# A change to a kernel

A Trainium2 kernel in raw Bass. Each change is traced through the code before it is run; then its result is given, and at the end why.

## The inputs

From the reference program:

~~~python
D_MODEL = 1024
BATCH = 1
SEQ = 256
DEPTH = 2
DEC_BATCH = 8
DEC_SEQ = 8
PAST_LEN = 256
PAGE_SIZE = 128
N_A_LAYERS = DEPTH // 2
N_B_LAYERS = DEPTH - N_A_LAYERS
A_HEADS = 8
A_DV = D_MODEL // A_HEADS
A_DK = A_DV // 2
A_HK = A_HEADS * A_DK
A_HV = A_HEADS * A_DV
A_PROJ = 2 * A_HK + 2 * A_HV + 2 * A_HEADS
MLSTM_CHUNK = 64
B_HEADS = 8
B_HD = D_MODEL // B_HEADS
B_HW = B_HEADS * B_HD
MOBA_BLOCK = 256
MOBA_TOPK = 3
PROMPT_Q_BLOCK = 16
D_FF = 2816
EPS = 1e-6
kernel_name = "yoco_mlstm_moba_macaron_step"
F32 = jnp.float32
_drawn_inputs = setup_inputs
def setup_inputs(seed: int = 0) -> dict:
    key = jax.random.key(seed)
    ks = jax.random.split(key, 24)
    n_pages = PAST_LEN // PAGE_SIZE
    n_pool = (DEC_BATCH * n_pages * 5) // 4
    nrm = jax.random.normal
    x_prompt = nrm(ks[0], (BATCH, SEQ, D_MODEL), F32)
    x_sample = nrm(ks[1], (DEC_BATCH, DEC_SEQ, D_MODEL), F32)
    state_c = 0.1 * nrm(ks[2], (N_A_LAYERS, DEC_BATCH, A_HEADS, A_DK, A_DV), F32)
    state_n = 0.1 * nrm(ks[3], (N_A_LAYERS, DEC_BATCH, A_HEADS, A_DK), F32)
    state_m = 0.5 * nrm(ks[4], (N_A_LAYERS, DEC_BATCH, A_HEADS), F32)
    cache_k = nrm(ks[5], (n_pool, PAGE_SIZE, B_HEADS, B_HD), F32)
    cache_v = nrm(ks[6], (n_pool, PAGE_SIZE, B_HEADS, B_HD), F32)
    page_table = jax.random.permutation(ks[7], n_pool)[:DEC_BATCH * n_pages].reshape(DEC_BATCH, n_pages).astype(jnp.int32)
    g_norm = 1.0 + 0.02 * nrm(ks[8], (DEPTH, 3, D_MODEL), F32)
    w_ffn_in = nrm(ks[9], (DEPTH, 2, D_MODEL, 2 * D_FF), F32) * D_MODEL ** -0.5
    w_ffn_out = nrm(ks[10], (DEPTH, 2, D_FF, D_MODEL), F32) * D_FF ** -0.5
    w_in_a = nrm(ks[11], (N_A_LAYERS, D_MODEL, A_PROJ), F32) * D_MODEL ** -0.5
    b_gate_a = jnp.concatenate([0.1 * nrm(ks[12], (N_A_LAYERS, A_HEADS), F32),
                                3.0 + 0.1 * nrm(ks[13], (N_A_LAYERS, A_HEADS), F32)], axis=-1)
    g_head_a = 1.0 + 0.02 * nrm(ks[14], (N_A_LAYERS, A_HV), F32)
    w_out_a = nrm(ks[15], (N_A_LAYERS, A_HV, D_MODEL), F32) * A_HV ** -0.5
    g_kv = 1.0 + 0.02 * nrm(ks[16], (D_MODEL,), F32)
    w_kv = nrm(ks[17], (D_MODEL, 2 * B_HW), F32) * D_MODEL ** -0.5
    w_q_b = nrm(ks[18], (N_B_LAYERS, D_MODEL, B_HW), F32) * D_MODEL ** -0.5
    w_out_b = nrm(ks[19], (N_B_LAYERS, B_HW, D_MODEL), F32) * B_HW ** -0.5
    g_final = 1.0 + 0.02 * nrm(ks[20], (D_MODEL,), F32)
    return {"x_prompt": x_prompt, "x_sample": x_sample, "state_c": state_c, "state_n": state_n,
            "state_m": state_m, "cache_k": cache_k, "cache_v": cache_v, "page_table": page_table,
            "g_norm": g_norm, "w_ffn_in": w_ffn_in, "w_ffn_out": w_ffn_out, "w_in_a": w_in_a,
            "b_gate_a": b_gate_a, "g_head_a": g_head_a, "w_out_a": w_out_a, "g_kv": g_kv,
            "w_kv": w_kv, "w_q_b": w_q_b, "w_out_b": w_out_b, "g_final": g_final}
def setup_inputs(seed=0):
    import zlib
    import numpy as np
    out = dict(_drawn_inputs(seed))
    spreads = {}
    factors = {'g_head_a': 5.491, 'g_kv': 8.074, 'g_final': 8.649}
    for name, (base, spread) in spreads.items():
        noise = np.random.default_rng([zlib.crc32(name.encode()), seed]).standard_normal(out[name].shape)
        drawn = base * np.exp(spread * noise) if base else spread * noise
        out[name] = __import__('jax').numpy.asarray(drawn.astype(out[name].dtype))
    for name, factor in factors.items():
        out[name] = (out[name] * factor).astype(out[name].dtype)
    return out
~~~

## The kernel

This version passes the check below. Parts that the changes do not touch are left out, as marked.

~~~python
from contextlib import ExitStack
import concourse.bass as bass
from concourse import mybir
D = 1024
KT = D // 128
TP, NB, TS = 256, 8, 8
NS = NB * TS
T = TP + NS
FF = 2816
FK = FF // 128
HALF = FK // 2
H = 8
DK, DV = 64, 128
HP = H // 2
PAST, PAGE = 256, 128
# ... lines 16 to 21 left out
QKV_UNITS, O_UNITS = 8, 4
C_ID, C_ONE, C_CAP, C_ND, C_NDS, C_BM, C_SL, C_B4 = 0, 128, 256, 704, 1088, 1376, 1384, 1392
C_COLS = 1396
QB, SLOT, RB = 4, 32, 160
R_HALF, R_MUL, R_NEG, R_DEL, R_M0 = 0, 256, 576, 896, 904
R_COLS = 1224
P_G, P_HEAD, P_BI, P_BF = 0, 64, 72, 73
P_COLS = 74
N_A0, N_A1, N_A2, N_KV, N_B0, N_B1, N_B2, N_FIN = range(8)
# ... lines 31 to 34 left out
        self.eng, self.sem, self.n = eng, sem, 0
# ... lines 36 to 39 left out
def trunk_program(nc, w_in, w_out, w_a, w_oa, w_kv, w_q, w_ob, w_gate, x_in, par_in, con_in, row_in,
# ... lines 41 to 46 left out
    with ctx:
        def sb(name, shape, dt=f32, where=ctx):
            return where.enter_context(nc.sbuf_tensor(name, shape, dt))
        def sem(name):
            return ctx.enter_context(nc.semaphore(name))
# ... lines 52 to 57 left out
        rms = sb("rms", [128, T])
        norm_room = sb("norm_room", [128, 4 * T])
        root, sqsum = norm_room[:, 0:T], norm_room[:, T:2 * T]
        sq = norm_room[:, 2 * T:4 * T].rearrange("p (s t) -> p s t", s=2)
# ... lines 62 to 72 left out
        par = sb("par", [128, P_COLS])
        wg = sb("wg", [128, KT, 40])
        epsc = sb("epsc", [128, 1])
        pages = sb("pages", [1, NB * NPG], i32)
        mhalf = sb("mhalf", [128, 3])
        rcol = sb("rcol", [128, 3])
        with ExitStack() as ov:
            with ExitStack() as own:
# ... lines 81 to 101 left out
                c0 = sb("c0", [128, 2, 4, DV + 1], f32, own)
                cn = sb("cn", [128, 4, DV + 1], f32, own)
# ... lines 104 to 124 left out
        ident, ones = con[:, C_ID:C_ID + 128], con[:, C_ONE:C_ONE + 128]
        spread_ident = ident.rearrange("p (a x) -> p a x", a=4)[:, :, 0:2 * TS]
        bank = [ctx.enter_context(nc.psum_tensor(f"bank{i}", [128, 512], f32)) for i in range(8)]
# ... lines 128 to 156 left out
        x_ready = sem("x_chunk_ready")
        hh_done = sem("h_hi_done")
        hl_done = sem("h_lo_done")
        sq_done = sem("squares_done")
        sum_done = sem("square_sum_done")
        ssq_done = sem("square_total_done")
        root_done = sem("root_done")
        rms_done = sem("rms_done")
        s_dve = sem("vector_steps")
# ... lines 166 to 172 stand in the diff
        gates_mm = sem("gates_multiplied")
        wgg_done = sem("gate_weights_scaled")
        abs_done = sem("gate_abs_done")
        ln_done = sem("gate_log_done")
        dm_done = sem("m0_minus_m_done")
        mt_done = sem("m_rows_done")
# ... lines 179 to 190 left out
        rcol_root = sem("token_roots_done")
        rcol_done = sem("token_factors_done")
# ... lines 193 to 210 left out
        c0_load = [sem("state_c_loaded0"), sem("state_c_loaded1")]
# ... lines 212 to 214 left out
        cn_done = sem("sample_state_done")
        cn_out = sem("sample_state_stored")
# ... lines 217 to 248 left out
        U_A = at; at += QKV_UNITS + O_UNITS
        U_OA = at; at += 4
# ... lines 251 to 260 left out
        V_LAST = (U_A + 3, U_A + 5, U_KV + 5, U_KV + 7)
        P_A = FK
        P_OA = P_A + 4
        P_KV = P_OA + FK
        P_Q = P_KV + 4 + FK
        P_OB = P_Q + 4
        P_FFN = [0, P_OA, P_KV + 4, P_OB]
# ... lines 268 to 273 stand in the diff
            return raw[:, 0, 512 * q:512 * q + 512].rearrange("p (c k x) -> p c k x", c=2, k=2)
        sq_room = k_all
        block = ctx.enter_context(nc.Block())
        def cached_at(r):
            return r - U_OB - 1 + EARLY if U_OB < r <= U_OB + RING_CACHE else None
        def unit_at(r):
            return r if r <= U_OB else r - RING_CACHE
# ... lines 281 to 289 left out
        def _(sp):
            def slot_free(r):
                before = r - RAW
                if before >= 0 and cached_at(before) is None:
                    sp.wait_ge(lo_done, unit_at(before) + 1)
                elif before >= 0:
                    sp.wait_ge(kv_used, cached_at(before) + 1)
            def load(r, src, w):
                slot_free(r)
                sp.dma_start(raw[:, r % RAW, 0:w], src).then_inc(loaded[r % RAW], 16)
            def ffn(f):
                base = raw_of(U_FFN[f])
                for k in range(RAW):
                    if f == 0 and k == 0:
                        for q in range(4):
                            sp.dma_start(raw[:, 0, 512 * q:512 * q + 512], w_in[0, 0][:, 512 * q:512 * q + 512]
                                         ).then_inc(w0_piece[q] if q < 3 else loaded[0], 16)
                            if q == 0:
                                sp.dma_start(par[:, :], par_in).then_inc(s_par, 16)
                            sp.dma_start(x[:, 2 * q:2 * q + 2, :], x_in[:, 2 * q:2 * q + 2, :]).then_inc(s_x[q], 16)
                        continue
                    if f == 0 and k == 1:
                        half = PAIR // 2
                        sp.dma_start(raw[:, 1, 0:half], w_in[0, 1][:, 0:half]).then_inc(w1_half, 16)
                        sp.dma_start(raw[:, 1, half:PAIR], w_in[0, 1][:, half:PAIR]).then_inc(loaded[1], 16)
                        continue
                    load(base + k, w_in[f, k], PAIR)
                    if f == 0 and k == 2:
                        sp.dma_start(con[:, :], con_in).then_inc(s_con, 16)
                        sp.dma_start(row[:, :], row_in).then_inc(s_con, 16)
                        sp.dma_start(wg[:, :, :], w_gate).then_inc(s_con, 16)
                        sp.dma_start(pages[:, :], pt_in).then_inc(s_pg, 16)
                with sp.Fori(0, (FK - RAW) // RAW) as i:
                    for j in range(RAW):
                        sp.wait_ge(lo_done, i * RAW + (U_FFN[f] + j + 1))
                        sp.dma_start(raw[:, (base + j) % RAW, 0:PAIR],
# ... lines 326 to 332 left out
            for k in range(QKV_UNITS + O_UNITS):
                load(U_A + k, w_a[k], PAIR)
            for k in range(4):
                load(U_OA + k, w_oa[k], PAIR)
# ... lines 337 to 343 left out
            sp.wait_ge(s_pg, 16)
            def page_of(c, j):
                at = NPG * (c % NB) + j
                page = sp.value_load(pages[0:1, at:at + 1], min_val=0, max_val=kc_in.shape[0] - 1)
                return (kc_in if c < NB else vc_in)[bass.ds(page, 1), :, :].rearrange("a p c -> p (a c)")
            def load_cache(c):
                r = raw_of_cache(c)
                slot_free(r)
                for j in range(NPG):
                    sp.dma_start(raw[:, r % RAW, j * 1024:j * 1024 + 1024], page_of(c, j)
                                 ).then_inc(loaded[r % RAW], 16)
            sp.wait_ge(unit_done, U_Q)
            def load_early(c, j):
                sp.dma_start(early_keys[c][j], page_of(c, j)).then_inc(early_loaded[c], 16)
            load_early(0, 0)
            load_early(0, 1)
            load_early(1, 0)
            load_cache(EARLY)
            sp.wait_ge(rms_done, 5)
            load_early(1, 1)
            for c in range(EARLY + 1, CACHE):
                load_cache(c)
# ... lines 366 to 375 stand in the diff
        @block.tensor
        def _(pe):
            def passes(out, wh, wl, mh, ml, first, last):
                pe.matmul(out, wh, mh, start=first, stop=False)
                pe.matmul(out, wh, ml, start=False, stop=False)
                return pe.matmul(out, wl, mh, start=False, stop=last)
            def chunk(out, s, c):
                for kt in range(KT):
                    mm = chunk_part(out, s, c, kt)
                return mm
# ... lines 386 to 389 left out
            def split_at_kt(count):
                return lambda kt: pe.wait_ge(hl_done, count + kt + 1)
            def pair_unit(n, p, n_at, p_at, h_wait=None, between=None, added=None, last_of_h=False):
                pe.wait_ge(lo_done, n + 1)
                if added:
                    pe.wait_ge(x_ready, added)
# ... lines 396 to 401 left out
                else:
                    for kt in range(KT):
# ... lines 404 to 407 left out
                        for c in range(2):
                            mm = chunk_part(bank[b + c][:, 0:T], n_at % 2, c, kt)
                        if last_of_h and kt < KT - 1:
                            mm.then_inc(h_free, 1)
                    mm.then_inc(unit_done, 1)
# ... lines 413 to 419 left out
            def total(j):
                if j == 0:
                    pe.wait_ge(sum_first, 1)
                    pe.wait_ge(s_con, 48)
                else:
                    pe.wait_ge(sum_done, KT * j)
                    pe.wait_ge(root_done, j)
                if j in (1, 3):
                    token_totals()
                pe.matmul(bank[6][:, 0:T], ones, sqsum[:, :], start=True, stop=True).then_inc(ssq_done, 1)
            def first_units():
# ... lines 431 to 433 left out
                for kt in range(KT):
# ... lines 435 to 439 left out
                    for c in range(2):
                        mm = chunk_part(bank[c][:, 0:T], 0, c, kt)
                mm.then_inc(unit_done, 1)
# ... lines 443 to 453 left out
            def ffn(f, h_wait, between, behind=None, values=0):
# ... lines 455 to 466 left out
                def out_chunk(m, m_at, wait_hidden):
                    out = bank[4 + m_at % 2][:, 0:T]
                    if m_at >= 2:
                        pe.wait_ge(x_ready, m + (XB[f] - 1))
                    for part in range(2):
                        pe.wait_ge(lo_done, m * 2 + (u + FK + part + 1))
                        s = (u + FK + part) % 2
                        for kt in range(HALF):
# ... lines 475 to 477 left out
                            mm = passes(out, w_hi[:, s, kt * 128:kt * 128 + 128],
                                        w_lo[:, s, kt * 128:kt * 128 + 128],
                                        f_hi[:, g, :], f_lo[:, g, :], g == 0, g == FK - 1)
                        mm.then_inc(unit_done, 1)
# ... lines 482 to 507 left out
            def value_unit(n, half, outs, last_of_h=False, sample_wait=None):
                pe.wait_ge(lo_done, n + 1)
                ks = range(4 * half, 4 * half + 4)
                if last_of_h and half:
                    for kt in ks:
                        for t in range(3):
                            mm = value_tile(n % 2, kt, t, outs[t])
                            if t < 2 and kt == KT - 1:
                                mm.then_inc(v_mm, 1)
                            if t == 1 and kt < KT - 1:
                                mm.then_inc(h_free, 1)
                else:
                    for t in range(3):
                        if t == 2 and sample_wait:
                            sample_wait()
                        for kt in ks:
                            mm = value_tile(n % 2, kt, t, outs[t])
# ... lines 525 to 530 left out
            def gates():
                total(1)
                pe.wait_ge(wgg_done, KT)
                for kt in range(KT):
                    mm = pe.matmul(bank[7][0:40, 0:T], wg[:, kt, :], x[:, kt, :],
                                   start=(kt == 0), stop=(kt == KT - 1))
                mm.then_inc(gates_mm, 1)
            def turn_rows():
# ... lines 539 to 543 left out
                for a in range(4):
                    at = TP + 2 * TS * a
                    mm = pe.matmul(bank[6][SLOT * a:SLOT * a + SLOT, 384:392], rows[:, at:at + SLOT],
# ... lines 547 to 549 left out
                for half in range(2):
                    mm = pe.matmul(bank[7][:, 0:32], row[:, R_HALF + 128 * half:R_HALF + 128 * half + 128],
# ... lines 552 to 554 left out
            def turn_keys(t):
# ... lines 556 to 560 left out
                for hp in range(HP):
                    mm = pe.transpose(bank[6 + t % 2][0:w, hp * 128:hp * 128 + 128],
# ... lines 563 to 582 left out
            def scores_of_two(h):
# ... lines 584 to 591 left out
                for keys, queries, at in ((slice(0, 128), slice(0, 256), 0), (slice(128, 256), slice(128, 256), 256),
                                          (slice(256, 384), slice(256, 320), 384)):
                    w = queries.stop - queries.start
                    for g in range(2):
                        r = slice(64 * g, 64 * g + 64)
                        mm = pe.matmul(score_bank[g][:, at:at + w], kT[r, hp, keys], qT[r, hp, queries],
                                       start=True, stop=True)
                mm.then_inc(head_s, 1)
            def head_outputs(h):
                W = DV + 1
# ... lines 602 to 616 left out
                for a in range(4):
                    at = 384 + 2 * TS * a
                    mm = pe.matmul(o[SLOT * a:SLOT * a + SLOT, 2 * W:3 * W], pmat[:, at:at + SLOT], v_tok[:, 2, h, :],
# ... lines 620 to 624 left out
                if h % 2 == 0:
                    for t in range(2):
                        for a in range(4):
                            pe.matmul(bank[2][32 * a:32 * a + 32, 0:DV + 1], kw[:, t, h * 64 + 32 * a:h * 64 + 32 * a + 32],
                                      v_tok[:, t, h + a // 2, :], start=(t == 0), stop=(t == 1),
                                      skip_group_check=True)
            def sample_states(h):
                pe.wait_ge(kwm_done, h + 1)
                for a in range(2):
                    for g in range(2):
                        r = slice(32 * g, 32 * g + 32)
                        mm = pe.matmul(state_part[2 * g + a], kwm[r, h % 2, 2 * a:2 * a + 2, :].rearrange("t b d -> t (b d)"),
# ... lines 637 to 689 left out
            units(U_KV, P_KV, 0, 1, h_wait=split_at_kt(4 * KT), between=lambda: total(3))
            pe.wait_ge(x_ready, 3 * KT)
            units(U_KV, P_KV, 1, 4)
            pe.wait_ge(hs_done, 4)
            pe.wait_ge(root_done, 4)
            pe.wait_ge(rcol_root, 2)
# ... lines 696 to 701 left out
            units(U_Q, P_Q, 0, 1, h_wait=split_at_kt(6 * KT), between=lambda: total(4))
# ... lines 703 to 709 left out
            def prompt_turn(h):
# ... lines 711 to 713 left out
                for i in range(3):
                    mm = pe.transpose(bank[6][:, i * 128:i * 128 + 128],
                                      pp[:, h % 2, i * 128:i * 128 + 128], ident)
                mm.then_inc(pr_t, 1)
# ... lines 718 to 729 left out
            def cache_scores(b):
# ... lines 731 to 735 left out
                for g in range(2):
                    out = bank[2 * g + b // 4]
                    if b < EARLY:
                        for j in range(NPG):
                            for k in range(QB):
                                c = (QB * g + k) * 128
                                mm = pe.matmul(out[SLOT * k:SLOT * k + SLOT, j * PAGE:j * PAGE + PAGE],
                                               q_spread[:, QB * g + k, b // 4, own], early_keys[b][j][:, c:c + 128],
                                               start=False, stop=(b % 4 == 3), skip_group_check=True)
                    else:
                        keys = raw[:, raw_of_cache(b) % RAW, :].rearrange("p (j h k) -> p j h k", j=NPG, h=H)
                        for k in range(QB):
                            mm = pe.matmul(out[SLOT * k:SLOT * k + SLOT, 0:PAST], q_spread[:, QB * g + k, b // 4, own],
                                           keys[:, :, QB * g + k, :], start=False, stop=(b % 4 == 3),
                                           skip_group_check=True)
                mm.then_inc(kv_used, 1)
            def turn_probs(i):
# ... lines 753 to 757 left out
                pe.transpose(bank[r][0:w, 256:384], ss[:, r, PAST + SLOT - w:PAST + SLOT], ident).then_inc(sm_t, 1)
            def cache_outputs(b):
# ... lines 760 to 770 left out
                for g in range(2):
                    r = 2 * g + q
                    for pg in range(NPG):
                        for k in range(QB):
                            v = pg * 1024 + (QB * g + k) * 128
                            mm = pe.matmul(outs[g][SLOT * k:SLOT * k + SLOT, :],
                                           p_spread[:, pg, r, k, own], raw[:, raw_at % RAW, v:v + 128],
                                           start=False, stop=(b % 4 == 3 and pg == 1), skip_group_check=True)
                    if g == 0 and b == NB - 1:
                        mm.then_inc(sm_og, 1)
                mm.then_inc(kv_used, 1)
            def turn_early_outputs():
                pe.wait_ge(sm_oc, 2)
                for g in range(2):
                    mm = pe.transpose(bank[4][:, g * 128:g * 128 + 128], o_rows[:, 2 * g, :], ident)
                mm.then_inc(sm_ot, 1)
            def turn_late_outputs(g):
# ... lines 788 to 793 left out
                pe.transpose(bank[5 - g][:, 0:128], o_rows[:, 2 * g + 1, :], ident).then_inc(sm_ot, 1)
            pe.wait_ge(pair_free, P_Q + 3)
            pe.wait_ge(x_ready, 4 * KT)
# ... lines 797 to 822 left out
                    if h == 5:
                        turn_early_outputs()
            turn_late_outputs(0)
            turn_late_outputs(1)
            prompt_outputs(H - 1)
            def attended_at_kt(kt):
                pe.wait_ge(pr_lo, kt + 1)
# ... lines 830 to 836 stand in the diff
            def split(n, n_at, r_val):
                for part in range(2):
                    split_half(n, n_at, r_val, part)
            def split_half(n, n_at, r_val, part):
                w = width(n_at) // 2
                if part == 0:
                    sc.wait_ge(loaded[raw_of(n_at) % RAW], r_val)
                    if n_at >= 2:
                        sc.wait_ge(unit_done, n - 1)
                sc.activation(w_hi[:, n_at % 2, part * w:part * w + w],
                              raw[:, raw_of(n_at) % RAW, part * w:part * w + w], ACT.Copy).then_inc(hi_done, 1)
# ... lines 848 to 850 left out
            def update(j, m, norm, xr):
                sc.wait_ge(*xr)
                if norm is not None:
                    h_split(m, norm)
                square(j, m)
            def square(j, m):
                c = KT * (j - 1) + m
                if c >= 2:
                    sc.wait_ge(sum_done, c - 1)
                sc.activation(sq[:, m % 2, :], x[:, m, :], ACT.Square).then_inc(sq_done, 1)
            def h_split(m, norm):
                sc.activation(h_hi[:, m, :], x[:, m, :], ACT.Copy,
                              scale=par[:, P_G + KT * norm + m:P_G + KT * norm + m + 1]).then_inc(hh_done, 1)
            def root_of(j):
                sc.wait_ge(ssq_done, j + 1)
                if j >= 1:
                    sc.wait_ge(rms_done, j)
                sc.activation(root[:, :], bank[6][:, 0:T], ACT.Sqrt, bias=epsc[:, 0:1], scale=1.0 / D
                              ).then_inc(root_done, 1)
                if j in (1, 3):
                    sc.activation(rcol[:, :], bank[6][:, 320:323], ACT.Sqrt, bias=epsc[:, 0:1], scale=1.0 / D
                                  ).then_inc(rcol_root, 1)
            def hidden(f, k, k_at):
# ... lines 874 to 879 left out
                sc.activation(dst, up[:, k_at % 2, :], ACT.Copy).then_inc(hid_hi, 1)
            def ffn(f, j_out, norm, post, xbase):
# ... lines 882 to 886 left out
                        split(i * 4 + n, n, i * 16 + loads_after(raw_of(n)))
                        hidden(f, i * 4 + (j - 1), j - 1)
                split_at(u + FK)
                hidden(f, FK - 2, FK - 2)
                split_at(u + FK + 1)
                hidden(f, FK - 1, FK - 1)
                split_at(u + FK + 2)
# ... lines 894 to 899 stand in the diff
            sc.wait_ge(s_par, 16)
            for q in range(4):
                if q < 3:
                    sc.wait_ge(w0_piece[q], 16)
                else:
                    sc.wait_ge(loaded[0], 16)
                sc.activation(piece(w_hi[:, 0, :], q), raw_piece(q), ACT.Copy
# ... lines 907 to 911 left out
            def first_post():
                half = PAIR // 2
                sc.wait_ge(w1_half, 16)
                sc.activation(w_hi[:, 1, 0:half], raw[:, 1, 0:half], ACT.Copy).then_inc(hi_done, 1)
                sc.wait_ge(loaded[1], 16)
                sc.activation(w_hi[:, 1, half:PAIR], raw[:, 1, half:PAIR], ACT.Copy).then_inc(hi_done, 1)
                for i in range(2):
                    sc.activation(sq_room[:, 4 * i:4 * i + 4, :], x[:, 4 * i:4 * i + 4, :], ACT.Square
# ... lines 920 to 922 left out
                root_of(0)
# ... lines 924 to 931 left out
                for i in range(2):
                    sc.activation(sel[32 * i:32 * i + 8, :, :],
                                  ident[0:8, 0:8].unsqueeze(2).to_broadcast([8, H, 128]), ACT.Copy).then_inc(sel_done, 1)
            ffn(0, 1, N_A1, first_post, 0)
            def gather_samples(count):
                sc.wait_ge(hl_done, count)
                for i, part in enumerate((h_hi, h_lo)):
                    sc.activation(hs[:, :, 64 * i:64 * i + 64], part[:, :, TP:T].bitcast(f32), ACT.Copy
                                  ).then_inc(hs_done, 1)
            def keep_prompt_values(i):
                sc.wait_ge(rcol_done, i // 2 + 1)
                for t in range(2):
                    sc.wait_ge(v_mm, 2 * i + t + 1)
                    sc.activation(v_tok[:, t, 4 * (i % 2):4 * (i % 2) + 4, 0:DV],
                                  V_BANKS[i][t].rearrange("p (h d) -> p h d", h=4), ACT.Copy,
                                  scale=rcol[:, t:t + 1]).then_inc(v_kept, 1)
            def lower_sample_values(i):
# ... lines 949 to 951 left out
                sc.activation(v_part, V_BANKS[i][2][64:128, :], ACT.Copy, scale=rcol[64:128, 2:3]).then_inc(v_half, 1)
            def tanh(c):
                sc.wait_ge(o_kept, c + 1)
                sc.activation(og[:, c, :], og[:, c, :], ACT.Tanh, scale=0.5).then_inc(tanh_done, 1)
# ... lines 956 to 962 left out
            sc.activation(fa[:, :], fa[:, :], ACT.Ln, bias=1.0).then_inc(ln_done, 1)
# ... lines 964 to 969 left out
            sc.activation(rows[96:104, 0:T], mt[:, :], ACT.Exp, scale=-1.0).then_inc(rows_b, 1)
# ... lines 971 to 973 left out
            sc.activation(neg_hl[0:8, :], neg[:, :], ACT.Copy).then_inc(neg_hi, 1)
# ... lines 975 to 985 left out
            sc.activation(cols[:, 2, 96:104], bank[6][:, 384:392], ACT.Copy).then_inc(cols_done, 1)
# ... lines 987 to 990 left out
            def decay(h):
                sc.wait_ge(d_done, h + 1)
                sc.wait_ge(qm_done, 2 * h + 2)
                sc.activation(dmat[:, 128:256], bank[4][:, 128:256], ACT.Exp, bias=cols[:, 0, h:h + 1]).then_inc(w_done, 1)
                for part in (slice(0, 128), slice(256, 448)):
                    sc.activation(dmat[:, part], dmat[:, part], ACT.Exp).then_inc(w_done, 1)
            def head_squares(h):
# ... lines 998 to 1000 left out
                sc.activation(den[:, :].unsqueeze(2),
                              bank[6][:, 0:3 * (DV + 1)].rearrange("p (t d) -> p t d", t=3)[:, :, DV:DV + 1],
                              ACT.Square).then_inc(ssq_h, 1)
                for t in range(3):
                    sc.activation(junk[:, t, :], bank[6][:, t * (DV + 1):t * (DV + 1) + DV], ACT.Square,
                                  accum_out=ssqh[:, t:t + 1]).then_inc(ssq_h, 1)
            def prompt_state(h):
# ... lines 1008 to 1010 left out
                sc.activation(cpn[:, :], bank[2][:, 0:DV + 1], ACT.Copy).then_inc(cp_done, 1)
            def head_scale(h):
# ... lines 1013 to 1015 left out
                for t in range(3):
                    sc.activation(ot[:, t, :], bank[6][:, t * (DV + 1):t * (DV + 1) + DV], ACT.Copy,
                                  scale=scl[:, t:t + 1]).then_inc(ot_done, 1)
            def z_split(h):
                sc.wait_ge(z_done, h + 1)
                sc.wait_ge(half_gain, 1)
                sc.activation(h_hi[:, h, :], og[:, h, :], ACT.Copy, scale=par[:, P_HEAD + h:P_HEAD + h + 1]
                              ).then_inc(hh_done, 1)
            decay(0)
            split_at(U_A + 9)
            tanh(0)
            for h in range(H):
# ... lines 1028 to 1030 left out
                if h + 1 < H:
                    decay(h + 1)
                    for k, part in HALVES.get(h, ()):
                        split_half(U_A + k, U_A + k, loads_after(U_A + k), part)
                    head_scale(h)
                    if h + 2 == H:
                        sc.wait_ge(unit_done, U_OA)
# ... lines 1038 to 1051 stand in the diff
                    update(2, 2 * k + c, None, (x_ready, KT + 2 * k + c + 1))
                if k < 2:
                    split_at(U_OA + 3 + k)
            def resplit(norm, n, x_last, stage):
                for m in range(KT):
                    if m < KT - 1:
                        sc.wait_ge(h_free, (KT - 1) * stage + m + 1)
                    else:
                        sc.wait_ge(unit_done, n + 1)
                    if m == KT - 2:
                        sc.wait_ge(x_ready, x_last)
                    h_split(m, norm)
            def after_oa():
                resplit(N_A2, U_OA + 3, 2 * KT, 0)
# ... lines 1066 to 1068 left out
                root_of(2)
                sc.wait_ge(s_out, 16)
                sc.wait_ge(cn_out, 16 * H)
# ... lines 1072 to 1074 left out
            update(3, KT - 1, N_KV, (x_ready, 3 * KT))
            root_of(3)
# ... lines 1077 to 1090 left out
            update(4, KT - 1, N_B1, (x_ready, 4 * KT))
# ... lines 1092 to 1102 left out
            def prompt_copy(h):
# ... lines 1104 to 1106 left out
                sc.activation(pt[:, h % 2, :], bank[6][:, 0:384], ACT.Copy).then_inc(pr_tc, 1)
            def prompt_hi(h):
                sc.wait_ge(pr_o, h + 1)
                sc.activation(h_hi[:, h, 0:TP], bank[7][:, 0:TP], ACT.Copy).then_inc(pr_hi, 1)
# ... lines 1111 to 1118 left out
            def early_hi():
                sc.wait_ge(sm_ot, 1)
                sc.activation(h_hi[:, :, TP:TP + SLOT], bank[4][:, 0:256].rearrange("p (h x) -> p h x", h=H),
                              ACT.Copy).then_inc(sm_hi, 1)
            def late_hi(g):
                sc.wait_ge(sm_ot, g + 2)
                sc.activation(h_hi[:, 4 * g:4 * g + 4, TP + SLOT:T],
                              bank[5 - g][:, 0:128].rearrange("p (h x) -> p h x", h=QB),
                              ACT.Copy).then_inc(sm_hi, 1)
# ... lines 1128 to 1151 left out
            for k in range(3):
                split_at(U_OB + 2 + k)
                for c in range(2):
                    update(5, 2 * k + c, None, (x_ready, 4 * KT + 2 * k + c + 1))
            def after_ob():
                resplit(N_B2, U_OB + 3, 5 * KT, 2)
                square(5, 6)
                square(5, 7)
# ... lines 1160 to 1167 stand in the diff
            def split(n, n_at):
                split_half(n, n_at, 0)
                split_half(n, n_at, 1)
            def split_half(n, n_at, part):
                w = width(n_at) // 2
                c = slice(part * w, part * w + w)
                ve.wait_ge(hi_done, n * 2 + (part + 1))
                ins = ve.tensor_tensor(w_lo[:, n_at % 2, c], raw[:, raw_of(n_at) % RAW, c],
                                       w_hi[:, n_at % 2, c].bitcast(f32), ALU.subtract)
                if part:
                    ins.then_inc(lo_done, 1)
# ... lines 1179 to 1181 left out
            def h_lo_of(m, norm, count):
                ve.wait_ge(hh_done, count)
                ve.scalar_tensor_tensor(out=h_lo[:, m, :], in0=x[:, m, :],
                                        scalar=par[:, P_G + KT * norm + m:P_G + KT * norm + m + 1],
                                        in1=h_hi[:, m, :].bitcast(f32), op0=ALU.mult, op1=ALU.subtract
                                        ).then_inc(hl_done, 1)
            def rms_of(j):
                ve.wait_ge(root_done, j + 1)
                ve.reciprocal(rms[:, :], root[:, :]).then_inc(rms_done, 1)
                if j in (1, 3):
                    ve.wait_ge(rcol_root, j // 2 + 1)
                    ve.reciprocal(rcol[:, :], rcol[:, :]).then_inc(rcol_done, 1)
                ve.wait_ge(rms_done, j + 1)
            def scaled(f, k, k_at, p):
                b = 4 if f == 0 and isinstance(k, int) and k == 2 else 2 * ((P_FFN[f] + k_at) % 2)
                ve.wait_ge(unit_done, k + (U_FFN[f] + 1))
                ve.tensor_tensor(gate[:, k_at % 2, :], bank[b][:, 0:T], rms[:, :], ALU.mult).then_inc(gate_ready, 1)
                ve.tensor_tensor(up[:, k_at % 2, :], bank[b + 1][:, 0:T], rms[:, :], ALU.mult).then_inc(pair_free, 1)
            def hidden(f, k, k_at):
# ... lines 1201 to 1203 left out
                ve.tensor_tensor(up[:, k_at % 2, :], up[:, k_at % 2, :], act[:, k_at % 2, :], ALU.mult
# ... lines 1205 to 1211 left out
            def add_out(f, m):
                ve.wait_ge(unit_done, U_FFN[f] + FK + 2 * m + 2)
                ve.scalar_tensor_tensor(out=x[:, m, :], in0=bank[4 + m % 2][:, 0:T], scalar=0.5,
                                        in1=x[:, m, :], op0=ALU.mult, op1=ALU.add).then_inc(x_ready, 1)
            def add_pair(u, p, k):
                ve.wait_ge(unit_done, u + k + 1)
                b = 2 * ((p + k) % 2)
                for c in range(2):
                    ve.tensor_tensor(x[:, 2 * k + c, :], bank[b + c][:, 0:T], x[:, 2 * k + c, :], ALU.add
                                     ).then_inc(x_ready, 1)
# ... lines 1222 to 1282 left out
            def project(k):
                b = 2 * ((P_A + k) % 2)
                ve.wait_ge(unit_done, U_A + k + 1)
# ... lines 1286 to 1294 left out
            def keep_sample_values(i):
                ve.wait_ge(unit_done, V_LAST[i] + 1)
                ve.wait_ge(v_half, i + 1)
                ve.wait_ge(rcol_done, i // 2 + 1)
                ve.scalar_tensor_tensor(out=v_tok[0:NS, 2, 4 * (i % 2):4 * (i % 2) + 4, 0:DV],
                                        in0=V_BANKS[i][2][0:NS, :].rearrange("p (h d) -> p h d", h=4),
                                        scalar=rcol[0:NS, 2:3], in1=v_part.rearrange("p (h d) -> p h d", h=4),
                                        op0=ALU.mult, op1=ALU.add).then_inc(v_sum, 1)
            def keep_gate(c):
                if c % 2:
                    ve.wait_ge(unit_done, U_A + QKV_UNITS + c // 2 + 1)
                else:
                    ve.wait_ge(o_even, c // 2 + 1)
                ve.tensor_tensor(og[:, c, :], bank[0][:, 0:T], rms[:, :], ALU.mult).then_inc(o_kept, 1)
# ... lines 1309 to 1317 left out
            ve.scalar_tensor_tensor(out=fa[:, :], in0=fz[:, :], scalar=-1.0, in1=fz[:, :],
                                    op0=ALU.mult, op1=ALU.max).then_inc(abs_done, 1)
# ... lines 1320 to 1383 left out
            def spread_queries(h):
                hp, r = h // 2, slice(64 * (h % 2), 64 * (h % 2) + 64)
                for half in range(2):
                    ve.tensor_tensor(
# ... lines 1388 to 1390 left out
                        ALU.mult).then_inc(qm_done, 1)
# ... lines 1392 to 1398 left out
            def weights(h):
                ve.wait_ge(head_s, h // 2 + 1)
                ve.wait_ge(w_done, 3 * h + 3)
                ve.tensor_tensor(pmat[:, 0:448], score_bank[h % 2][:, 0:448], dmat[:, :], ALU.mult).then_inc(p_done, 1)
            def variances(h):
                ve.wait_ge(ssq_h, 4 * h + 4)
                chain.link(ve.scalar_tensor_tensor(out=den[:, :].unsqueeze(2), in0=den[:, :].unsqueeze(2), scalar=EPS,
                                                   in1=least[:, :, h:h + 1], op0=ALU.mult, op1=ALU.max))
                ve.scalar_tensor_tensor(out=var[:, :], in0=ssqh[:, :], scalar=1.0 / DV, in1=den[:, :],
                                        op0=ALU.mult, op1=ALU.add).then_inc(s_in, 1)
            def states(h):
                ve.wait_ge(head_st, h + 1)
                ve.wait_ge(cp_done, h // 2 + 1)
                if h >= 1:
                    ve.wait_ge(cn_out, 16 * h)
                for a in range(4):
                    ins = ve.scalar_tensor_tensor(
                        out=cn[:, a, :], in0=c0[:, h % 2, a, :], scalar=acb[:, a, h:h + 1],
                        in1=state_part[a], op0=ALU.mult, op1=ALU.add)
                ins.then_inc(cn_done, 1)
            def gated(h):
                ve.wait_ge(ot_tr, h + 1)
                ve.wait_ge(tanh_done, h + 1)
                ve.scalar_tensor_tensor(out=og[:, h, :], in0=og[:, h, :], scalar=1.0, in1=bank[3][:, 0:T],
                                        op0=ALU.add, op1=ALU.mult).then_inc(z_done, 1)
            def z_split(h):
                ve.wait_ge(hh_done, 2 * KT + h + 1)
                ve.wait_ge(half_gain, 1)
                ve.scalar_tensor_tensor(out=h_lo[:, h, :], in0=og[:, h, :], scalar=par[:, P_HEAD + h:P_HEAD + h + 1],
                                        in1=h_hi[:, h, :].bitcast(f32), op0=ALU.mult, op1=ALU.subtract
                                        ).then_inc(hl_done, 1)
# ... lines 1430 to 1433 left out
            split_at(U_A + 9)
# ... lines 1435 to 1437 left out
            for h in range(H):
                if h + 1 < H:
                    decay(h + 1)
                    spread_queries(h + 1)
                ve.wait_ge(head_o, h + 1)
                if h + 1 < H:
# ... lines 1444 to 1454 stand in the diff
                    for k, part in HALVES.get(h, ()):
                        split_half(U_A + k, U_A + k, part)
                    keep_gate(h + 1)
                    if h + 2 == H:
                        z_split(0)
                    gated(h)
                    if h + 2 == H:
                        z_split(1)
                else:
# ... lines 1464 to 1472 stand in the diff
            split_at(U_OA + 3)
            add_pair(U_OA, P_OA, 2)
            split_at(U_OA + 4)
            def after_oa():
                for m in range(KT):
                    if m == KT - 2:
                        add_pair(U_OA, P_OA, 3)
                    h_lo_of(m, N_A2, 3 * KT + m + 1)
                split_at(U_FFN[1] + 1)
                rms_of(2)
                ve.wait_ge(s_out, 16)
                ve.wait_ge(cn_out, 16 * H)
                ve.wait_ge(cp_out_s, 16 * H // 2)
            ffn(1, N_KV, 4 * KT, after_oa)
            def kv_post(k):
                b = 2 * ((P_KV + k) % 2)
                ve.wait_ge(unit_done, U_KV + k + 1)
                for c in range(2):
                    ins = ve.tensor_tensor(k_all[:, 2 * k + c, :], bank[b + c][:, 0:T], rms[:, :], ALU.mult)
# ... lines 1492 to 1495 left out
            rms_of(3)
# ... lines 1497 to 1534 left out
            def prompt_bias(h):
# ... lines 1536 to 1538 left out
                ve.scalar_tensor_tensor(out=pp[:, h % 2, :], in0=con[:, C_ND:C_ND + 384], scalar=SLOPE[h],
                                        in1=bank[5][:, 0:384], op0=ALU.mult, op1=ALU.add).then_inc(pr_b, 1)
# ... lines 1541 to 1562 left out
            def spread_probs(i):
# ... lines 1564 to 1571 left out
                ve.reciprocal(sst[:, 2, r:r + 1], sst[:, 1, r:r + 1]).then_inc(sm_r, 1)
            def last_rows():
                ve.wait_ge(kv_used, 2 * NB)
                ve.wait_ge(sm_r, 4)
                ve.tensor_scalar(o_rows[:, 3, :], bank[2][:, 0:DV], sst[:, 2, 3:4], None, ALU.mult
# ... lines 1577 to 1607 left out
                split_at(U_OB + 2 + k)
            def after_ob():
                for m in range(KT):
                    if m == KT - 2:
                        add_pair(U_OB, P_OB, 3)
                    h_lo_of(m, N_B2, 7 * KT + m + 1)
                split_at(U_FFN[3] + 1)
# ... lines 1615 to 1629 stand in the diff
                        gp.wait_ge(ssq_done, j)
                        gp.tensor_copy(sqsum[:, :], sq[:, m % 2, :]).then_inc(sum_done, 1)
                    else:
                        gp.wait_ge(sum_done, c)
                        gp.tensor_tensor(sqsum[:, :], sqsum[:, :], sq[:, m % 2, :], ALU.add).then_inc(sum_done, 1)
            gp.memset(epsc[:, :], EPS).then_inc(s_set, 1)
            gp.memset(sel[:, :, :].bitcast(f32), 0.0).then_inc(sel_set, 1)
            gp.memset(mhalf[:, :], -0.5).then_inc(s_set, 1)
            gp.memset(v_tok[:, :, :, DV:DV + 1], 1.0).then_inc(s_set, 1)
            gp.memset(v_tok[:, 2, :, 0:DV], 0.0).then_inc(s_set, 1)
            gp.wait_ge(s_set, 4)
            add_squares(1)
            gp.wait_ge(unit_done, U_A)
            gp.memset(neg_hl[:, :].bitcast(f32), 0.0)
            gp.memset(rows[:, T:T + 2 * TS], 1.0)
            gp.memset(rows[:, 0:T], 0.0).then_inc(zero_done, 1)
            gp.memset(kT[:, :, T:384], 0.0).then_inc(zero_done, 1)
            gp.memset(cols[:, 2, :], 1.0).then_inc(zero_done, 1)
            gp.memset(pmat[:, 448:512], 0.0)
            gp.memset(qm[:, :, :, :], 0.0).then_inc(zero_done, 1)
            for h in range(2):
                gp.dma_start(c0[:, h, :, :], c0_in[h]).then_inc(c0_load[h], 16)
            gp.wait_ge(mo_done, 2)
            gp.dma_start(m_out, mo[:, :]).then_inc(s_out, 16)
# ... lines 1654 to 1666 stand in the diff
            gp.wait_ge(v_sum, 4)
            gp.dma_start(k_out, k_all[:, :, :]).then_inc(s_out, 16)
            gp.dma_start(v_out, v_tok[:, :, :, 0:DV]).then_inc(s_out, 16)
            add_squares(4)
            gp.wait_ge(unit_done, U_Q)
            gp.memset(q_spread[:, :, :, :], 0.0).then_inc(spread_set, 1)
# ... lines 1673 to 1679 stand in the diff
    p = np.arange(128)[:, None]
    con[:, C_ID:C_ID + 128] = np.eye(128)
    con[:, C_ONE:C_ONE + 128] = 1.0
    s, t = p, np.arange(256)[None, :]
    con[:, C_CAP:C_CAP + 256] = np.where(s <= t, 0.0, -BIG)
    con[:, C_CAP + 256:C_CAP + 384] = np.where(s <= t[:, :128], 0.0, -BIG)
# ... lines 1686 to 1706 left out
def _pair_units(w, first, second):
# ... lines 1708 to 1710 left out
    for u, (i, j) in enumerate(zip(first, second)):
# ... lines 1712 to 1721 left out
def kernel(**inputs):
# ... lines 1723 to 1735 left out
    par = np.zeros((128, P_COLS), np.float32)
# ... lines 1737 to 1746 left out
    c0 = np.empty((H, 2, DK, 4, DV + 1), np.float32)
    c0[..., 0:DV] = a["state_c"][0].reshape(4, 2, H, DK, DV).transpose(2, 1, 3, 0, 4)
    c0[..., DV] = a["state_n"][0].reshape(4, 2, H, DK).transpose(2, 1, 3, 0)
# ... lines 1750 to 1792 left out
~~~

## The check

Each version is built for the chip and then run in the instruction-level simulator with its race detector on. The run must end, and the outputs must be finite and agree with the reference within bounds. A version can fail by a data race, a semaphore race, a deadlock, NaN or inf, wrong values, a read of memory that it has not written, or a refusal by the build. The simulator fills memory that was never written with NaN and refuses most reads of bytes that still belong to an earlier tile.

## Change 1, to the kernel above

~~~diff
--- before.py
+++ after.py
@@ -166,7 +166,10 @@
         s_act = sem("scalar_steps")
         s_out = sem("outputs_stored")
         s_y = sem("y_stored")
-        y_done = sem("y_chunk_done")
+        y_done = sem("y_part_done")
+        y_gained = sem("y_chunk_times_gain")
+        y_factor = sem("y_factor_spread")
+        tok_first = sem("first_seven_token_totals")
         mo_done = sem("last_m_gathered")
         spread_set = sem("spread_zeros_set")
         cp_out_s = sem("prompt_state_stored")
@@ -268,6 +271,7 @@
         HALVES = {1: ((10, 0),), 2: ((10, 1),), 3: ((11, 0),), 4: ((11, 1),), 5: ((12, 0),), 6: ((12, 1),),
                   7: ((13, 0), (13, 1))}
         XB = [0, 2 * KT, 3 * KT, 5 * KT]
+        Y_PARTS = ((0, 2), (2, 4), (4, 6), (6, 7), (7, 8))
         def piece(t, q):
             return t.rearrange("p (c k x) -> p c k x", c=2, k=KT)[:, :, 2 * q:2 * q + 2, :]
         def raw_piece(q):
@@ -366,10 +370,10 @@
             for k in range(1, 4):
                 load(raw_of(U_OB + k), w_ob[k], PAIR)
             ffn(3)
-            for m in range(KT):
-                sp.wait_ge(y_done, m + 1)
-                sp.dma_start(y_out[:, m, :], x[:, m, :]).then_inc(s_y, 16)
-            sp.wait_ge(s_y, 16 * KT)
+            for i, (m, e) in enumerate(Y_PARTS):
+                sp.wait_ge(y_done, i + 1)
+                sp.dma_start(y_out[:, m:e, :], x[:, m:e, :]).then_inc(s_y, 16)
+            sp.wait_ge(s_y, 16 * len(Y_PARTS))
             sp.wait_ge(cn_out, 16 * H)
             sp.wait_ge(cp_out_s, 16 * H // 2)
             sp.wait_ge(s_out, 16 * 3)
@@ -830,7 +834,23 @@
                 pe.wait_ge(sm_lo, kt // 4 + 2)
             units_to_x(U_OB, P_OB, 4 * KT, 0, 4, attended_at_kt)
             ffn(3, split_at_kt(7 * KT), None, lambda: total(5))
-            total(6)
+            pe.wait_ge(sum_done, KT * 5 + 7)
+            pe.wait_ge(root_done, 6)
+            for t in range(3):
+                mm = pe.matmul(bank[6][:, 320 + t:321 + t], norm_room[:, T + 128 * t:T + 128 * t + 128], ones[:, 0:1],
+                               start=(t == 0), stop=False, skip_group_check=True)
+            mm.then_inc(tok_first, 1)
+            pe.wait_ge(sq_done, KT * 6)
+            for t in range(3):
+                mm = pe.matmul(bank[6][:, 320 + t:321 + t], norm_room[:, 2 * T + 128 * t:2 * T + 128 * t + 128],
+                               ones[:, 0:1], start=False, stop=True, skip_group_check=True)
+            mm.then_inc(ssq_done, 1)
+            pe.wait_ge(rcol_done, 3)
+            for t in range(3):
+                n = min(128, T - 128 * t)
+                mm = pe.matmul(bank[7][:, 128 * t:128 * t + n], rcol[0:n, t:t + 1].to_broadcast([n, 128]),
+                               ident[0:n, 0:n], start=True, stop=True)
+            mm.then_inc(y_factor, 1)
         @block.scalar
         def _(sc):
             chain = Chain(sc, s_act)
@@ -894,6 +914,9 @@
                 for m in range(1, KT):
                     split_at(u + FK + 2 * m + 1)
                     update(j_out, m - 1, norm, (x_ready, xbase + m))
+                    if f == 3 and m <= 6:
+                        sc.activation(x[:, m - 1, :], x[:, m - 1, :], ACT.Copy,
+                                      scale=par[:, P_G + KT * N_FIN + m - 1:P_G + KT * N_FIN + m]).then_inc(y_gained, 1)
                     split_at(u + FK + 2 * m + 2)
             sc.wait_ge(s_set, 1)
             sc.activation(root[:, 0:1], epsc[:, :], ACT.Sqrt)
@@ -1038,14 +1061,16 @@
                         z_split(0)
                         z_split(1)
                     tanh(h + 1)
+                    if h + 2 == H:
+                        z_split(2)
                 else:
-                    z_split(2)
-                    z_split(3)
+                    for g in range(3, 6):
+                        z_split(g)
                     head_scale(h)
-                    for g in range(4, H):
-                        z_split(g)
+                    z_split(6)
                     for k, part in HALVES.get(h, ()):
                         split_half(U_A + k, U_A + k, loads_after(U_A + k), part)
+                    z_split(7)
             split_at(U_OA + 2)
             for k in range(3):
                 for c in range(2):
@@ -1160,8 +1185,14 @@
                 split_at(U_FFN[3] + 1)
                 root_of(5)
             ffn(3, 6, None, after_ob, 5 * KT)
-            update(6, KT - 1, None, (x_ready, 6 * KT))
-            root_of(6)
+            sc.activation(rcol[:, 0:1], epsc[:, :], ACT.Sqrt)
+            sc.wait_ge(x_ready, 6 * KT)
+            sc.wait_ge(sum_done, KT * 5 + 7)
+            sc.wait_ge(tok_first, 1)
+            sc.activation(sq[:, 0, :], x[:, KT - 1, :], ACT.Square).then_inc(sq_done, 1)
+            sc.wait_ge(ssq_done, 7)
+            sc.activation(rcol[:, :], bank[6][:, 320:323], ACT.Sqrt, bias=epsc[:, 0:1], scale=1.0 / D
+                          ).then_inc(rcol_root, 1)
         @block.vector
         def _(ve):
             chain = Chain(ve, s_dve)
@@ -1444,11 +1475,12 @@
                     spread_keys(h + 1)
                 if h % 2 == 0:
                     weights(h + 1)
+                if h + 1 == H:
+                    z_split(2)
                 variances(h)
                 if h % 2 and h + 1 < H:
                     weights(h + 1)
                 if h + 1 == H:
-                    z_split(2)
                     z_split(3)
                 states(h)
                 if h + 1 < H:
@@ -1464,9 +1496,9 @@
                     for g in range(4, H - 1):
                         z_split(g)
                     gated(h)
+                    split_half(U_OA + 1, U_OA + 1, 0)
                     z_split(h)
-                    for k, part in HALVES.get(h, ()):
-                        split_half(U_A + k, U_A + k, part)
+                    split_half(U_OA + 1, U_OA + 1, 1)
             add_pair(U_OA, P_OA, 0)
             split_at(U_OA + 2)
             add_pair(U_OA, P_OA, 1)
@@ -1615,15 +1647,22 @@
                 rms_of(5)
             ffn(3, None, 0, after_ob)
             add_out(3, KT - 1)
-            rms_of(6)
-            for m in range(KT):
-                ve.scalar_tensor_tensor(out=x[:, m, :], in0=x[:, m, :],
-                                        scalar=par[:, P_G + KT * N_FIN + m:P_G + KT * N_FIN + m + 1],
-                                        in1=rms[:, :], op0=ALU.mult, op1=ALU.mult).then_inc(y_done, 1)
+            ve.wait_ge(rcol_root, 3)
+            ve.reciprocal(rcol[:, :], rcol[:, :]).then_inc(rcol_done, 1)
+            ve.wait_ge(y_factor, 1)
+            for m, e in Y_PARTS:
+                if e - m == 2:
+                    ve.wait_ge(y_gained, e)
+                    ve.tensor_tensor(x[:, m:e, :], x[:, m:e, :], bank[7][:, 0:T].unsqueeze(1).to_broadcast([128, 2, T]),
+                                     ALU.mult).then_inc(y_done, 1)
+                else:
+                    ve.scalar_tensor_tensor(out=x[:, m, :], in0=x[:, m, :],
+                                            scalar=par[:, P_G + KT * N_FIN + m:P_G + KT * N_FIN + m + 1],
+                                            in1=bank[7][:, 0:T], op0=ALU.mult, op1=ALU.mult).then_inc(y_done, 1)
         @block.gpsimd
         def _(gp):
-            def add_squares(j):
-                for m in range(KT):
+            def add_squares(j, count=KT):
+                for m in range(count):
                     c = KT * (j - 1) + m
                     gp.wait_ge(sq_done, c + 1)
                     if m == 0:
@@ -1654,13 +1693,13 @@
             for h in range(H):
                 gp.wait_ge(s_in, h + 1)
                 gp.tensor_tensor(scl[:, :], var[:, :], mhalf[:, :], ALU.pow).then_inc(s_pow, 1)
+                gp.wait_ge(cn_done, h + 1)
+                if h + 2 < H:
+                    gp.dma_start(c0[:, h % 2, :, :], c0_in[h + 2]).then_inc(c0_load[h % 2], 16)
+                gp.dma_start(cs_out[h], cn[:, :, :]).then_inc(cn_out, 16)
                 if h % 2 == 0:
                     gp.wait_ge(cp_done, h // 2 + 1)
                     gp.dma_start(cp_out[h:h + 2].rearrange("h d v -> (h d) v"), cpn[:, :]).then_inc(cp_out_s, 16)
-                gp.wait_ge(cn_done, h + 1)
-                gp.dma_start(cs_out[h], cn[:, :, :]).then_inc(cn_out, 16)
-                if h + 2 < H:
-                    gp.dma_start(c0[:, h % 2, :, :], c0_in[h + 2]).then_inc(c0_load[h % 2], 16)
             add_squares(2)
             add_squares(3)
             gp.wait_ge(v_kept, 8)
@@ -1673,7 +1712,7 @@
             gp.memset(p_spread[:, :, :, :, :], 0.0).then_inc(spread_set, 1)
             gp.memset(p_new[:, :, :], 0.0).then_inc(spread_set, 1)
             add_squares(5)
-            add_squares(6)
+            add_squares(6, KT - 1)
 def _constants():
     import numpy as np
     con = np.zeros((128, C_COLS), np.float32)
~~~

### Trace

1. Hunks, in order.
 - Semaphores: `y_done` is renamed; `y_gained`, `y_factor` and `tok_first` are new. `Y_PARTS` holds five ranges of x chunks.
 - SP: five output DMAs replace eight, on `y_done` and `s_y`.
 - PE: `total(6)` becomes six one-column matmuls into bank 6 columns 320 to 322, then three matmuls into bank 7.
 - ACT: x chunks 0 to 5 are scaled in place in `ffn(3)`; `z_split` calls and a unit split are reordered; the tail writes `sq[:, 0, :]` and `rcol`.
 - DVE: `z_split(2)` moves up, the halves of unit `U_OA + 1` surround `z_split(7)`, and the tail multiplies x by bank 7.
 - GpSimd: `add_squares` takes a count; the `c0`, `cn` and `cpn` DMAs are reordered.

2. SP counts. `Y_PARTS` covers 0..8 without overlap. Trip 0 waits `y_done` 1 and stores chunks 0 and 1; trip 2 waits 3 and stores 4 and 5; trip 4 waits 5 and stores chunk 7. DVE increments `y_done` once per part in the same order. The closing wait is 16 x 5 = 80, with exactly five DMAs on `s_y`. The counts agree.

3. Do the sums of squares reach the new waits? Rounds 1 to 6 start at c = 0, 8, ..., 40. `add_squares(6, KT - 1)` runs m = 0..6, leaving `sum_done` at 47. PE and ACT both wait `KT * 5 + 7` = 47. In `ffn(3)`, `update(6, m - 1)` covers chunks 0..6, taking `sq_done` to 47; the tail square makes 48, which is PE's `KT * 6`. Its m = 0 wait is `ssq_done` 6, given by `total(5)`. No remaining printed wait asks for `sum_done` 48, `root_done` 7 or `rms_done` 7.

4. Which bytes do the token matmuls read? T = 320; `norm_room` has 1280 columns: root 0..320, `sqsum` 320..640, sq slot 0 640..960, sq slot 1 960..1280.
 - First set: t = 0 reads 320..448, t = 1 reads 448..576, t = 2 reads 576..704. The last runs 64 columns into sq slot 0.
 - Second set: 640..768, 768..896, 896..1024. The last runs 64 columns into slot 1.
 
 The overruns are in bounds and hold finite squares, and they affect only output partitions 64 to 127 of column 322. The later matmul takes `n = min(128, 64)` partitions for t = 2, so those values are dropped.

5. Can ACT overwrite slot 0 while PE reads 640..704? The square of chunk 7 now writes slot 0, not slot 1. ACT first waits `sum_done` 47, so GpSimd has read chunk 6 from there, and then `tok_first` 1, which rides on the third PE matmul. That write is ordered behind both readers. PE's second set waits `sq_done` 48; slot 1 was last written for chunk 5, earlier on ACT, and nothing writes it again.

6. Written-bits in bank 6. The t = 0 matmul has `start=True` and clears the bits of the whole bank; the Trainium skill's PSUM page states that the clear covers the bank on the written quadrants. Columns 321 and 322 then find clear bits and overwrite. The second set finds set bits on all three columns and adds. Nothing clears between, since the six are consecutive in that bank on PE. The old reader, `root_of(5)`, is covered by `pe.wait_ge(root_done, 6)`, roots 0 to 5 making six. `skip_group_check=True` covers the interleaved groups.

7. Tail chain. PE gives `ssq_done` 7 (six totals before). ACT reads bank 6 columns 320..323 and writes `rcol`, giving `rcol_root` 3 (rounds 1 and 3 gave two). DVE takes the reciprocal, giving `rcol_done` 3; PE waits 3, writes bank 7 and raises `y_factor`. ACT's `x_ready` 48 comes from `add_out(3, KT - 1)`, which DVE issues before its wait. PE's wait on `sq_done` depends on `tok_first`, issued earlier on PE. No cycle.

8. The warm-up `sc.activation(rcol[:, 0:1], epsc[:, :], ACT.Sqrt)` has no semaphore. Is an older reader of column 0 open? The printed reader of columns 0 and 1 is ACT's own `keep_prompt_values`; DVE's reads column 2. The second write of column 0 is on strict-FIFO ACT, with the chunk 7 square's completion passing through PE and back before it. Closed by `sc.wait_ge(ssq_done, 7)`. `epsc` is set and waited on long before.

9. Bank 7 operands. The stationary operand is `rcol[0:n, t:t+1]` broadcast to [n, 128] with step 0; the moving one is `ident[0:n, 0:n]`. out[i, j] = rcol[j], the token's factor on every partition. Columns are 0..128, 128..256, 256..320, within 512. Each has start and stop, with no later accumulation, so repeated clearing is harmless. The Trainium skill's range for fast weight loading includes step 0 and excludes fp32 from that mode, so no rule met here forbids this read. The last earlier bank 7 users, the prompt outputs, feed the `pr_lo` waits in `U_OB`'s first unit.

10. In-place gain. For m = 1..6 ACT waits `x_ready` 40 + m, squares chunk m - 1, then rewrites it. m = 1 rewrites chunk 0 and m = 6 chunk 5; the slice's last column is P_G + 56 + 5. Could another engine still use the chunk? `add_out` touches only its own chunk, already counted by `x_ready`; with norm None no `h_split` or `h_lo_of` follows for round 6. On ACT the square precedes the write in program order, with no wait between them. DVE's three wide parts wait `y_gained` 2, 4 and 6, matching six increments.

11. DVE tail. The wide form reads x from SBUF and one PSUM tensor, `bank[7]` repeated over two chunks: one PSUM input, SBUF output, fp32. Chunks 6 and 7 are unscaled, and their instruction supplies the gain itself, so each chunk gets the gain once. Their DVE writes are separated from the read by the `x_ready`, `rcol_root` circuit.

12. `z_split` order. On ACT `hh_done` still rises in order 0..7. z 2 follows `tanh(7)`, and needs `z_done` 3, long given. z 3 to 5 need `z_done` up to 6, from `gated(5)` in DVE trip 5. Only then comes `head_scale(7)`. DVE trip 7 runs z 2 before `variances(7)`: it needs `hh_done` 19, which ACT gives in trip 6 after `tanh(7)`, and `keep_gate(7)` is in DVE trip 6. z 6 needs `gated(6)`, in trip 6. ACT z 7 needs `gated(7)`, which needs the transposes after `head_scale(7)`, ahead of it on ACT. For overwriting, ACT waits `unit_done` U_OA in trip 6, and DVE's `keep_gate(7)` waits the same count. No cycle.

13. Moved split. HALVES[7] is unit 13, and U_OA = U_A + 12, so `U_OA + 1` is the same unit. ACT order: z 6, half 0, half 1, z 7. DVE order: `gated(7)`, half 0, z 7, half 1. Half 0 needs only the earlier ACT half. `lo_done` still rises once, on half 1.

14. GpSimd loop. Trip 0: pow, `cn_done` 1, load `c0` slot 0 for head 2, store `cn`, then store `cpn`. `states(h)` has read `c0[:, h % 2]` before `cn_done` h + 1. Does the late `cpn` store close a ring? `states(h)` waits `cp_done`, not `cp_out_s`. The lines of `prompt_state` that wait are left out; the next one, for head 2, can need at most the store of trip 0, which trip 0 issues. `states(h + 1)` waits `cn_out` 16(h + 1), also issued in trip h. Totals are unchanged.

15. Weighing. No fault is found. The riskiest new access is PE's overrun of `sqsum` into sq slot 0, closed by `sc.wait_ge(tok_first, 1)`. What remains open is the builder's view of the step-0 stationary operand and the detector's handling of unsemaphored ACT reuse. The forecast is that the version passes.

Verdict before the run: it passes the check (chance of passing: 85 in 100).

### Result

The version passed the check. It also gave the right result on a Trainium2 chip.

## Why change 1 passed

A near version deadlocked:

~~~text
DeadlockException: Deadlock detected!
simulate(): machine quiescent with 6 timeline(s) still parked — deadlock:
  The program has branches, so an instruction said to be still to come may never run.
  Core 0: ACT is stuck at I-7339 (EventSemaphore, just before kernel.py:1192): square_sum_done (Sem139) is 47 and must be >= 55. Everything found on this core that adds to it has run; PL I-9405 (TensorTensor, kernel.py:1673) is the last in program order.
[cut]
~~~

From that version to this one:

~~~diff
--- before.py
+++ after.py
@@ -835,5 +835,5 @@
             units_to_x(U_OB, P_OB, 4 * KT, 0, 4, attended_at_kt)
             ffn(3, split_at_kt(7 * KT), None, lambda: total(5))
-            pe.wait_ge(sum_done, KT * 6 + 7)
+            pe.wait_ge(sum_done, KT * 5 + 7)
             pe.wait_ge(root_done, 6)
             for t in range(3):
@@ -841,5 +841,5 @@
                                start=(t == 0), stop=False, skip_group_check=True)
             mm.then_inc(tok_first, 1)
-            pe.wait_ge(sq_done, KT * 7)
+            pe.wait_ge(sq_done, KT * 6)
             for t in range(3):
                 mm = pe.matmul(bank[6][:, 320 + t:321 + t], norm_room[:, 2 * T + 128 * t:2 * T + 128 * t + 128],
@@ -1188,5 +1188,5 @@
             sc.activation(rcol[:, 0:1], epsc[:, :], ACT.Sqrt)
             sc.wait_ge(x_ready, 6 * KT)
-            sc.wait_ge(sum_done, KT * 6 + 7)
+            sc.wait_ge(sum_done, KT * 5 + 7)
             sc.wait_ge(tok_first, 1)
             sc.activation(sq[:, 0, :], x[:, KT - 1, :], ACT.Square).then_inc(sq_done, 1)
~~~

The easiest place to break is the set of counts around round 6 of the squares, because the change ends that round one chunk early.

Rounds are numbered 1 to 6, and `square` counts from `KT * (j - 1)`. Five full rounds raise `sum_done` by 40, and `add_squares(6, KT - 1)` adds seven, so it ends at 47. ACT and PE wait for exactly that in `KT * 5 + 7`. The tail square is the 48th increment of `sq_done`, which PE awaits as `KT * 6`.

The near version used multipliers that are one too high: `KT * 6 + 7` is 55 and `KT * 7` is 56. Its message names ACT, stuck at an EventSemaphore with `square_sum_done` at 47 and needing 55, and says every found increment has run. That is the scalar hunk. PE's first wait has the same 55, so PE is likely parked as well, though the printed part names only ACT. Its 56 on `sq_done` could not be met either, but that wait was not reached.

The deciding rule comes from the code and the message: a wait can ask no more than the total of all increments that the program makes on that semaphore. With 47 the scalar wait also orders the reuse of `sq` slot 0 behind GpSimd's last read, and `tok_first` orders it behind PE's overrun.

The trace in hindsight. The forecast was right. Step 3 decided it: it counted 47 for `sum_done` and 48 for `sq_done`, the numbers the near version got wrong. Step 5 then used the 47 for the reuse of slot 0.

Step 8 is false in one statement: `keep_prompt_values` is not the only printed reader of columns 0 and 1 of `rcol`, because DVE's `ve.reciprocal(rcol[:, :], rcol[:, :])` in `rms_of` reads and writes all three columns. Its conclusion stands, since `keep_prompt_values` waits `rcol_done` on ACT, up to 2, before the warm-up.

Step 14 rested in part on the unprinted waits of `prompt_state`, and said so. The run settles the two doubts left at the end: the builder accepted the step-0 stationary operand, which also gave the right result on the chip, and the detector reported nothing about the unsemaphored write of `rcol`. The detector's silence settles nothing about the chip.

To carry over. When a change shortens the last round of a producer that counts on one semaphore, recount the total from the producer's own starting index, and compare every wait on it, on each engine, with that total.
